# Transformer layer with gated recurrence, pooling, attentions, MLP and product-key memory

A Trainium2 kernel in raw Bass, and a series of changes to it. Each change is traced through the code, then its result is given.

The kernel runs one layer as five hand-synchronised engine programs. The sync engine streams weight blocks into four `raw` buffers. The tensor engine multiplies them into two alternating PSUM banks, raising `gemm_done` after each group of matmuls, and the scalar and vector engines empty each bank and raise `drained`, which the tensor engine waits for before it writes that bank again. In the last part the gpsimd engine gathers table rows for sixteen passes: `down_rows` into eight `RD` slots for the vector engine's dots, `up_rows` into eight `RU` slots for the tensor engine's sums, with row numbers held in `cur`. Semaphore counts alone order the engines, and most thresholds are computed from the unit, block or pass number.

## The inputs

The reference program's inputs, by name, type and shape:

~~~text
x: float32 [1, 256, 1024]
w_in: float32 [1, 1024, 7168]
lb_logits: float32 [2, 1024]
hgrn_norm_g: float32 [1, 1024]
w_a: float32 [1, 1024, 1024]
w_pool: float32 [1, 4, 256, 256]
pool_scale: float32 [1, 1024]
w_out: float32 [1, 1024, 1024]
ln1_g: float32 [1, 1024]
ln1_b: float32 [1, 1024]
w_up: float32 [1, 1024, 4096]
w_down: float32 [1, 4096, 1024]
ln2_g: float32 [1, 1024]
ln2_b: float32 [1, 1024]
mem_2: float32 [1, 256, 1024]
norm_mix_g_2: float32 [1, 1024]
w_in_2: float32 [1, 1024, 4608]
moba_w_proj_2: float32 [1, 512, 1024]
gmlp_norm_g_2: float32 [1, 512]
gmlp_w_s_2: float32 [1, 8, 128, 128]
gmlp_b_s_2: float32 [1, 8, 128]
gmlp_w_proj_2: float32 [1, 512, 1024]
w_out_2: float32 [1, 1024, 1024]
norm_xa_g_2: float32 [1, 1024]
norm_mem_g_2: float32 [1, 1024]
xa_w_q_2: float32 [1, 1024, 512]
xa_w_kv_2: float32 [1, 1024, 1024]
xa_w_o_2: float32 [1, 512, 1024]
norm_ffn_g_2: float32 [1, 1024]
peer_w_q_2: float32 [1, 1024, 2048]
peer_subkeys_2: float32 [1, 8, 2, 128, 128]
peer_w_down_2: float32 [1, 16384, 1024]
peer_w_up_2: float32 [1, 16384, 1024]
final_g_2: float32 [1024]
~~~

## The kernel

This version passes the check below. Parts that the changes do not touch are left out, as marked.

~~~python
from contextlib import ExitStack
import numpy as np
import concourse.bass as bass
import concourse.mybir as mybir
P = 128
T = 256
MT = T // P
D = 1024
DC = D // P
HEADS = 8
CH = 16
NCH = T // CH
FF = 4096
MH, MHD = 8, 64
XH, XHD = 4, 128
PH, NK, TOPK = 8, 128, 16
ALPHA = 2.0 ** 0.25
LN_EPS, RMS_EPS = 1e-5, 1e-6
NEG = -1e30
LOWEST = -3.0e38
F32 = mybir.dt.float32
U32 = mybir.dt.uint32
ALU = mybir.AluOpType
ACT = mybir.ActivationFunctionType
AX = mybir.AxisListType.X
STAGES = [
# ... lines 27 to 32 left out
BLOCK, UNIT, RING = {}, {}, {}
# ... lines 34 to 41 left out
NBLOCKS = _b
AUX = {}
# ... lines 44 to 49 left out
VEC = {n: 8 * i for i, n in enumerate(
    ["lb0", "lb1", "hg", "ps", "ln1g", "ln1b", "mixg", "xag", "memg"])}
NVEC = 8 * len(VEC)
# ... lines 53 to 58 left out
NCON = _c
class Steps:
    def __init__(self, eng, sem):
        self.eng, self.sem, self.n, self.dyn = eng, sem, 0, 0
        self.met = None
    def do(self, ins):
        ins.then_inc(self.sem, 1)
        self.n += 1
    def sync(self):
        self.wait(self.sem, self.dyn + self.n)
    def wait(self, sem, value):
        if self.met and not isinstance(value, int):
            value = self.eng.to_reg(value)
            self.eng.wait_ge(*self.met)
        self.eng.wait_ge(sem, value)
    def then(self, ins):
        self.do(ins)
        self.sync()
    def loop(self, start, end, per):
        return _Loop(self, start, end, per)
class _Loop:
    def __init__(self, steps, start, end, per):
        self.s, self.a, self.b, self.per = steps, start, end, per
    def __enter__(self):
        self.cm = self.s.eng.Fori(self.a, self.b)
        i = self.cm.__enter__()
        self.n0 = self.s.n
        self.s.dyn = (i - self.a) * self.per if self.a else i * self.per
        return i
    def __exit__(self, *e):
        assert e[0] is not None or self.s.n - self.n0 == self.per, (self.s.n - self.n0, self.per)
        self.s.dyn = 0
        self.s.n = self.n0 + self.per * (self.b - self.a)
        return self.cm.__exit__(*e)
def build(nc, weights, vecs, consts, xT, x, mem, rows, gws, gbs, subkeys, w_down, w_up, out):
    ctx = ExitStack()
    with ctx:
        BASE = 16512
        SMALL = 15872
        UB = 8192
        at = [BASE]
        def small(name, shape, dt=F32):
            size = int(np.prod(shape[1:])) * 4
            t = nc.alloc_sbuf_tensor_at(name, shape, dt, offset=at[0])
            at[0] += (size + 31) // 32 * 32
            assert at[0] <= BASE + SMALL, (name, at[0] - BASE)
            return t
        def unit(name, u, shape, dt=F32, off=0):
            size = int(np.prod(shape[1:])) * 4
            o = BASE + SMALL + u * UB + off
            assert o + size <= BASE + SMALL + 24 * UB
            return nc.alloc_sbuf_tensor_at(name, shape, dt, offset=o)
        def sem(name):
            return ctx.enter_context(nc.semaphore(name))
        con = small("con", [P, NCON])
        vec = small("vec", [P, NVEC])
        def C(n):
            o, k = CON[n]
            return con[:, o:o + k]
# ... lines 118 to 122 left out
        Q = unit("Q", 14, [P, HEADS, T])
        FK = unit("FK", 15, [P, HEADS, T])
        KE = unit("KE", 16, [P, HEADS, T])
        G = unit("G", 17, [P, HEADS, T])
        EG = unit("EG", 18, [P, HEADS, T])
        KI = unit("KI", 19, [P, HEADS, T])
        VN = unit("VN", 15, [P, MT, HEADS, P])
        KEe = unit("KEe", 17, [P, MT, HEADS, P])
        KEo = unit("KEo", 18, [P, MT, HEADS, P])
        PT = unit("PT", 20, [P, MT, HEADS, P])
        S = unit("S", 21, [P, 2, HEADS, P])
        OG = unit("OG", 22, [P, HEADS, T])
        PV = unit("PV", 23, [P, DC, T])
        sumA = unit("sumA", 12, [P, DC, T + 16])
        sumB = unit("sumB", 12, [P, 6, T + 16], off=8 * (T + 16) * 4)
        GA = unit("GA", 19, [P, DC, T])
        GB = unit("GB", 16, [P, DC, T])
        SQ = unit("SQ", 20, [P, HEADS, MT, P])
        DG = unit("DG", 17, [P, HEADS * MT, P])
        MB = unit("MB", 14, [P, DC, T])
        AM = unit("AM", 18, [P, 2, T])
        MEM = unit("MEM", 21, [P, MT, D])
        XR = unit("XR", 23, [P, MT, D])
        LNR = unit("LNR", 22, [P, 2, D])
        HT = unit("HT", 14, [P, FF // P, T])
        RL = unit("RL", 20, [P, 2, T])
        KX = unit("KX", 8, [P, XH, T])
        VX = unit("VX", 8, [P, MT, XH * XHD], off=4096)
        XN = unit("XN", 21, [P, MT, D])
        GA2 = unit("GA2", 14, [P, DC, T])
        GB2 = unit("GB2", 15, [P, DC, T])
        QR = unit("QR", 16, [P, 2, 2, T])
        KR = unit("KR", 16, [P, 2, 2, T], off=4096)
        V2 = unit("V2", 17, [P, MT, 512])
        GU = unit("GU", 17, [P, 4, T], off=4096)
        GV = unit("GV", 18, [P, MT, 512])
        WS = unit("WS", 18, [P, 8, P], off=4096)
        R1 = unit("R1", 9, [P, 2, T])
        R2 = unit("R2", 9, [P, 2, T], off=2048)
        AS = unit("AS", 19, [P, 4, 384])
        ATT = unit("ATT", 20, [P, 4, 384])
        AT = unit("AT", 10, [P, 4, T])
        GM = unit("GM", 11, [P, 4, T])
        GR = unit("GR", 20, [P, 512], off=6144)
        BS = unit("BS", 19, [P, 4, P], off=6144)
        ZB = unit("ZB", 21, [P, 2, MT, P])
        MA = unit("MA", 9, [P, DC, T])
        QX = unit("QX", 16, [P, XH, T])
        XS = unit("XS", 19, [P, XH * MT, T])
        XT = unit("XT", 20, [P, XH, 2, T])
        AXo = unit("AXo", 12, [P, 4, T])
        HN = unit("HN", 21, [P, MT, D])
        QP = unit("QP", 14, [P, 16, T])
        SK = unit("SK", 16, [P, 16, NK])
        SC = unit("SC", 17, [P, MT, 16, NK])
        RD = [unit(f"RD{s}", s // 2, [P, D], off=4096 * (s % 2)) for s in range(8)]
        RU = [unit(f"RU{s}", 4 + s // 2, [P, D], off=4096 * (s % 2)) for s in range(8)]
        DIAG = unit("DIAG", 19, [P, TOPK, P])
        JUNK = unit("JUNK", 20, [P, D])
        YO = unit("YO", 8, [P, MT, D])
        lbd = small("lbd", [P, 16])
        lb = small("lb", [P, 8])
        lbx = small("lbx", [P, 8])
        DEC = small("DEC", [P, NCH, HEADS])
        st16 = small("st16", [P, 16])
        bst = small("bst", [P, MT, 4, 6])
        mv = small("mv", [P, MT, 2])
        rst = small("rst", [P, MT])
        ssq = small("ssq", [P, MT, 4])
        msq = small("msq", [P, MT])
        mrs = small("mrs", [P, MT])
        amx = small("amx", [P, 8])
        asm = small("asm", [P, 8])
        IDX = small("IDX", [P, 16, TOPK], U32)
        cur = small("cur", [P, 3, TOPK], U32)
        GW = small("GW", [P, 16, TOPK])
        dots = small("dots", [P, 2, TOPK])
        act_d = small("act_d", [P, 2, TOPK])
        coef = small("coef", [P, 2, TOPK])
        sS = small("sS", [P, 2, NK])
        sW = small("sW", [P, 256])
        cand = small("cand", [P, 16, 16])
        eq = small("eq", [P, 16, 16])
        tv = small("tv", [P, 2, 16])
        ti = small("ti", [P, 2, 16], U32)
        tif = small("tif", [P, 2, 16])
        cv = small("cv", [P, 16])
        cp = small("cp", [P, 2, 16], U32)
        cpf = small("cpf", [P, 2, 16])
        ef = small("ef", [P, 2, 16])
        gx = small("gx", [P, 16])
        gs = small("gs", [P, 2])
        psum = ctx.enter_context(nc.psum_tensor("ps", [P, 8, 512], F32))
        def bank(r):
            return psum[:, r % 2, :]
        def aux(a):
            return psum[:, 2 + a % 2, :]
        raw_ready = [sem(f"raw_ready{s}") for s in range(4)]
        gemm_done = sem("gemm_done")
        drained = [sem(f"drained{s}") for s in range(2)]
        aux_done = sem("aux_done")
        aux_drained = [sem(f"aux_drained{s}") for s in range(2)]
# ... lines 225 to 238 left out
        ln_var, ln_std, ln_z, ln_op = sem("ln_var"), sem("ln_std"), sem("ln_z"), sem("ln_op")
        relu_done, h_ready, x_res = sem("relu_done"), sem("h_ready"), sem("x_res")
        rms_sq, rms_ms, rms_sd, rms_z, rms_op = (
            sem("rms_sq"), sem("rms_ms"), sem("rms_sd"), sem("rms_z"), sem("rms_op"))
        x_new = sem("x_new")
        quad_done, quad_read = sem("quad_done"), sem("quad_read")
        att_max, att_exp, att_p, att_t, att_op = (
            sem("att_max"), sem("att_exp"), sem("att_p"), sem("att_t"), sem("att_op"))
        gv_sq, gv_ms, gv_sd, gv_n, ws_masked, gm_op = (
            sem("gv_sq"), sem("gv_ms"), sem("gv_sd"), sem("gv_n"), sem("ws_masked"), sem("gm_op"))
        m2_ready, ax_op, hn_ready = sem("m2_ready"), sem("ax_op"), sem("hn_ready")
        top_v, top_e, idx_ready = sem("top_v"), sem("top_e"), sem("idx_ready")
        rd_in = [sem(f"rd_in{s}") for s in range(8)]
        ru_in = [sem(f"ru_in{s}") for s in range(8)]
        dot_done, gelu_done, coef_ready, dg_ready, up_done = (
            sem("dot_done"), sem("gelu_done"), sem("coef_ready"), sem("dg_ready"), sem("up_done"))
        fin_x, fin_sq, fin_ms, fin_sd, fin_y, stored = (
            sem("fin_x"), sem("fin_sq"), sem("fin_ms"), sem("fin_sd"), sem("fin_y"), sem("stored"))
        def group(eng, stage, j):
            last = UNIT[stage] + (4 * j + 3 if stage == "down" else j)
            eng.wait_ge(gemm_done, last + 1)
            return bank(RING[stage] + j)
        def drain(ins, stage, j):
            ins.then_inc(drained[(RING[stage] + j) % 2], 1)
        def wait_drained(eng, stage, j):
            r = RING[stage] + j
            eng.wait_ge(drained[r % 2], r // 2 + 2)
        def wait_stage(eng, stage, n):
            for j in range(max(0, n - 2), n):
                wait_drained(eng, stage, j)
        def batch(eng, name, j=0):
            a = AUX[name] + j
            eng.wait_ge(aux_done, a + 1)
            return aux(a)
        def drain_aux(ins, name, j=0):
            ins.then_inc(aux_drained[(AUX[name] + j) % 2], 1)
        def wait_aux(eng, name, j=0):
            a = AUX[name] + j
            eng.wait_ge(aux_drained[a % 2], a // 2 + 1)
        def v3(ap, n):
            return ap.rearrange("p (a b) -> p a b", a=n)
        block = ctx.enter_context(nc.Block())
        @block.sync
        def _(sp):
            sp.dma_start(con[:, :], consts).then_inc(small_in, 16)
            sp.dma_start(vec[:, :], vecs).then_inc(small_in, 16)
            sp.dma_start(opA[:, :, :], xT).then_inc(x_in, 16)
            def load(b, s, used):
                if used is not None:
                    sp.wait_ge(gemm_done, used)
                sp.dma_start(raw[s][:, :, :].rearrange("p a b -> p (a b)"),
                             weights[b] if isinstance(b, int) else
                             weights[bass.ds(b, 1)].rearrange("a p n -> (a p) n")
                             ).then_inc(raw_ready[s], 16)
            b = 0
            while b < NBLOCKS:
                n = 0
                if b % 4 == 0 and b >= 4:
                    d = last_unit[b - 4] - b
                    while b + n < NBLOCKS and last_unit[b + n - 4] - (b + n) == d:
                        n += 1
                    n = n // 4 * 4
                if n >= 8:
                    with sp.Fori(0, n // 4) as i:
                        for s in range(4):
                            load(i * 4 + (b + s), s, i * 4 + (b + s + d + 1))
                    b += n
                else:
                    load(b, b % 4, last_unit[b - 4] + 1 if b >= 4 else None)
                    b += 1
            sp.wait_ge(fin_y, 2)
            sp.dma_start(out.rearrange("(m p) d -> p m d", p=P), YO[:, :, :]).then_inc(stored, 16)
            sp.wait_ge(stored, 16)
        @block.tensor
        def _(pe):
            def take(b, n=1):
                for x_ in range(b, b + n):
                    pe.wait_ge(raw_ready[x_ % 4], 16 * (x_ // 4 + 1))
            def free_bank(r):
                pe.wait_ge(drained[r % 2], r // 2 + 1)
            def across(dst, w, op, k, first=True, last=True):
                for c in range(2):
                    for i in range(k):
                        mm = pe.matmul(dst[:, c * T:(c + 1) * T], w[:, i, c * P:(c + 1) * P],
                                       op[:, i, :], start=(i == 0), stop=(i == k - 1))
                return mm
            def down(dst, w, op, k, first=True, last=True):
                for m in range(MT):
                    for i in range(k):
                        mm = pe.matmul(dst[:, m * 256:(m + 1) * 256], op[:, i, m * P:(m + 1) * P],
                                       w[:, i, :], start=(first and i == 0 and m == 0),
                                       stop=(last and i == k - 1), skip_group_check=True)
                return mm
            def one(stage, j, op, kind):
                r, b = RING[stage] + j, BLOCK[stage] + j
                take(b)
                free_bank(r)
                kind(bank(r), raw[b % 4][:, :, :], op, DC).then_inc(gemm_done, 1)
            def halves(stage, j, op, kind):
                b = BLOCK[stage] + j
                take(b)
                for h in range(2):
                    r = RING[stage] + 2 * j + h
                    free_bank(r)
                    kind(bank(r), raw[b % 4][:, 4 * h:4 * h + 4, :], op, 4).then_inc(gemm_done, 1)
            def free_aux(name, j=0):
                a = AUX[name] + j
                if a >= 2:
                    pe.wait_ge(aux_drained[a % 2], a // 2)
                return aux(a)
            def transposes(name, j, pieces):
                dst = free_aux(name, j)
                for n, src in enumerate(pieces):
                    mm = pe.transpose(dst[:, n * P:(n + 1) * P], src, ident)
                mm.then_inc(aux_done, 1)
            def to_across(name, src, j):
                transposes(name, j, [src[:, m, c * P:(c + 1) * P] for c in (2 * j, 2 * j + 1)
                                     for m in range(MT)])
            pe.wait_ge(small_in, 32)
            pe.wait_ge(x_in, 16)
            with pe.Fori(0, 2) as i:
                for s in range(4):
                    pe.wait_ge(raw_ready[s], i * 16 + 16)
                    pe.wait_ge(drained[s % 2], i * 2 + (s // 2 + 1))
                    across(bank(s), raw[s][:, :, :], opA, DC).then_inc(gemm_done, 1)
            for j in range(4):
                one("i", j, opA, down)
            def ke_turn(n):
                m, q = n // 2, n % 2
                if n == 0:
                    pe.wait_ge(hg_ready, 3)
                transposes("kT", n, [KE[:, 4 * q + h, m * P:(m + 1) * P] for h in range(4)])
            def scores(n):
                m, q = n // 2, n % 2
                dst = free_aux("sc", n)
                for h in range(4):
                    t = slice(m * P, (m + 1) * P)
                    mm = pe.matmul(dst[:, h * P:(h + 1) * P], KI[:, 4 * q + h, t], Q[:, 4 * q + h, t],
                                   start=True, stop=True)
                mm.then_inc(aux_done, 1)
            def intra(q):
                wait_aux(pe, "sc", 2)
                wait_aux(pe, "sc", 3)
                for h in range(4 * q, 4 * q + 4):
                    dst = psum[:, 4 + h // 2, (h % 2) * T:(h % 2 + 1) * T]
                    for m in range(MT):
                        mm = pe.matmul(dst[:, m * P:(m + 1) * P], VN[:, m, h, :], PT[:, m, h, :],
                                       start=(h % 2 == 0 and m == 0), stop=True,
                                       skip_group_check=True)
                mm.then_inc(intra_done, 1)
# ... lines 389 to 439 left out
            def pool_group(g):
                r = RING["pool"] + g
                free_bank(r)
                across(bank(r), raw[BLOCK["pool"] % 4][:, 2 * g:2 * g + 2, :],
                       opB[:, 2 * g:2 * g + 2, :], 2).then_inc(gemm_done, 1)
            take(BLOCK["pool"])
            pool_group(0)
            pool_group(1)
# ... lines 448 to 466 left out
            for j in range(2):
                one("xk", j, opB, across)
            pe.wait_ge(ln_z, 1)
            for j in range(4):
                to_across("ln1T", XR, j)
            wait_aux(pe, "ln1T", 2)
            wait_aux(pe, "ln1T", 3)
            b0, r0 = BLOCK["up"], RING["up"]
            with pe.Fori(0, 4) as i:
                for s in range(4):
                    b, r = b0 + s, r0 + s
                    pe.wait_ge(raw_ready[b % 4], i * 16 + 16 * (b // 4 + 1))
                    pe.wait_ge(drained[r % 2], i * 2 + (r // 2 + 1))
                    across(bank(r), raw[b % 4][:, :, :], opC, DC).then_inc(gemm_done, 1)
            for j in range(4):
                r = RING["down"] + j
                free_bank(r)
                for k in range(4):
                    b = BLOCK["down"] + 4 * j + k
                    take(b)
                    if j == 0:
                        pe.wait_ge(h_ready, 4 * k + 4)
                    down(bank(r), raw[b % 4][:, :, :], HT[:, 8 * k:8 * k + 8, :], DC,
                         first=(k == 0), last=(k == 3)).then_inc(gemm_done, 1)
            for j in range(2):
# ... lines 492 to 502 left out
            def att_scores(a):
                if a == 0:
                    wait_stage(pe, "k2", 2)
                else:
                    pe.wait_ge(quad_read, 2)
                for part in range(2):
# ... lines 509 to 516 left out
            def att_turn(a):
                pe.wait_ge(att_p, a + 1)
                for h in range(4):
                    for n in range(3):
                        mm = pe.transpose(psum[:, 4 + h, n * P:(n + 1) * P],
                                          AS[:, h, n * P:(n + 1) * P], ident)
                mm.then_inc(quad_done, 1)
# ... lines 524 to 537 left out
            def spatial(n):
                dst = free_aux("z", n)
                for c in range(2):
                    for m in range(MT):
                        for half in range(2):
                            g = 2 * (2 * n + c) + half
                            mm = pe.matmul(dst[64 * half:64 * half + 64,
                                               (c * MT + m) * P:(c * MT + m + 1) * P],
                                           GV[:, m, g * 64:(g + 1) * 64], WS[:, g, :],
                                           start=True, stop=True, skip_group_check=True)
                mm.then_inc(aux_done, 1)
# ... lines 549 to 560 left out
            att_turn(1)
            pe.wait_ge(gv_n, 2)
            pe.wait_ge(ws_masked, 1)
            one("gb2", 0, opC, across)
# ... lines 565 to 611 left out
            for j in range(2):
                halves("xo", j, AXo, down)
            pe.wait_ge(hn_ready, 2)
            for j in range(4):
                to_across("h4T", HN, j)
            wait_aux(pe, "h4T", 2)
            wait_aux(pe, "h4T", 3)
            b0, r0 = BLOCK["pq"], RING["pq"]
            with pe.Fori(0, 2) as i:
                for s in range(4):
                    b, r = b0 + s, r0 + s
                    pe.wait_ge(raw_ready[b % 4], i * 16 + 16 * (b // 4 + 1))
                    pe.wait_ge(drained[r % 2], i * 2 + (r // 2 + 1))
                    across(bank(r), raw[b % 4][:, :, :], opB, DC).then_inc(gemm_done, 1)
            wait_stage(pe, "pq", 8)
            pe.wait_ge(sk_in, 16)
            for n in range(8):
                m, q = n // 4, n % 4
                dst = free_aux("psc", n)
                for k in range(4):
                    mm = pe.matmul(dst[:, k * P:(k + 1) * P], QP[:, 4 * q + k, m * P:(m + 1) * P],
                                   SK[:, 4 * q + k, :], start=True, stop=True)
                mm.then_inc(aux_done, 1)
            for m in range(MT):
                for n in range(2):
                    pe.matmul(psum[:, 4 + 2 * m + n, :], C("zero").broadcast_to([P, P]),
                              SK[:, 0:4, :].rearrange("p a b -> p (a b)"), start=True, stop=False,
                              skip_group_check=True)
                with pe.Fori(0, 8) as h:
                    for k in range(TOPK):
                        it = h + 8 * m
                        if k % 8 == 0:
                            pe.wait_ge(dg_ready, it * 2 + (k // 8 + 1))
                        pe.wait_ge(ru_in[k % 8], it * 32 + 16 * (k // 8 + 1))
                        for n in range(2):
                            mm = pe.matmul(psum[:, 4 + 2 * m + n, :], DIAG[:, k, :],
                                           RU[k % 8][:, n * 512:(n + 1) * 512], start=False,
                                           stop=True, skip_group_check=True)
                        mm.then_inc(up_done, 1)
        @block.scalar
        def _(act):
# ... lines 653 to 711 left out
                        st.do(ins)
                drain_aux(ins, "memT", j)
            act.wait_ge(ln_var, 1)
            act.activation(rst[:, :], rst[:, :], ACT.Sqrt).then_inc(ln_std, 1)
            act.wait_ge(gemm_done, UNIT["wo"] + 4)
            for j in range(2):
                pb = group(act, "xk", j)
                drain(act.activation(KX[:, 2 * j:2 * j + 2, :], v3(pb, 2), ACT.Copy), "xk", j)
            r0 = RING["up"]
            with act.Fori(0, 4) as i:
                for s in range(4):
                    act.wait_ge(gemm_done, i * 4 + (UNIT["up"] + s + 1))
                    act.activation(RL[:, :, :], v3(bank(r0 + s), 2), ACT.Relu
                                   ).then_inc(drained[(r0 + s) % 2], 1)
                    act.wait_ge(drained[(r0 + s) % 2], i * 2 + ((r0 + s) // 2 + 2))
                    act.activation(HT[:, bass.ds(i * 8 + 2 * s, 2), :], RL[:, :, :], ACT.Square
                                   ).then_inc(h_ready, 1)
                    act.wait_ge(h_ready, i * 4 + (s + 1))
            act.wait_ge(x_res, 1)
            act.dma_start(LNR[:, :, :], rows[2:4, :].partition_broadcast(P)).then_inc(rows_in, 16)
            act.wait_ge(ln_var, 2)
            act.activation(rst[:, :], rst[:, :], ACT.Sqrt).then_inc(ln_std, 1)
            def mean_squares(n, dst, deps):
                for m in range(MT):
                    st.do(act.activation(dst[:, m, :], XR[:, m, :], ACT.Square,
                                         accum_out=ssq[:, m, 0:1]))
                st.sync()
                act.activation(rst[:, :], ssq[:, :, 0], ACT.Copy).then_inc(rms_sq, 1)
                act.wait_ge(rms_ms, n)
                act.activation(rst[:, :], rst[:, :], ACT.Sqrt).then_inc(rms_sd, 1)
            act.wait_ge(x_new, 1)
            mean_squares(1, XN, None)
            act.wait_ge(gemm_done, UNIT["down"] + 16)
            act.dma_start(GR[:, :], rows[4:5, 0:512].rearrange("a n -> (a n)").partition_broadcast(P)
# ... lines 746 to 755 left out
            def exps(a):
                act.wait_ge(att_max, a + 1)
                for h in range(4):
                    for m in range(MT):
                        sl = slice(0, P) if m == 0 else slice(P, 3 * P)
                        ins = act.activation(AS[:, h, sl], AS[:, h, sl], ACT.Exp,
                                             bias=amx[:, 2 * h + m:2 * h + m + 1],
                                             accum_out=asm[:, 2 * h + m:2 * h + m + 1])
                        if (h, m) != (3, 1):
                            st.do(ins)
                ins.then_inc(att_exp, 1)
            def turned(a, n, src, dst):
                act.wait_ge(quad_done, n)
                act.activation(dst, src, ACT.Copy).then_inc(att_t, 1)
            exps(0)
            for j in range(2):
                pb = group(act, "gu", j)
                drain(act.activation(GU[:, 2 * j:2 * j + 2, :], v3(pb, 2), ACT.Gelu_apprx_tanh), "gu", j)
            for j in range(2):
                pb = group(act, "gv", j)
                drain(act.activation(GV[:, :, 256 * j:256 * j + 256], v3(pb, 2), ACT.Gelu_apprx_tanh),
                      "gv", j)
            turned(0, 2, psum[:, 4:8, 0:384], ATT[:, :, :])
            wait_stage(act, "gv", 2)
            act.wait_ge(rms_z, 1)
            for m in range(MT):
                st.do(act.activation(ZB[:, :, :, :].rearrange("p a b c -> p (a b c)"), GV[:, m, :],
                                     ACT.Square, accum_out=ssq[:, m, 1:2]))
                st.sync()
            act.activation(ssq[:, :, 2], ssq[:, :, 1], ACT.Copy).then_inc(gv_sq, 1)
            act.wait_ge(gv_ms, 1)
            act.activation(ssq[:, :, 2], ssq[:, :, 2], ACT.Sqrt).then_inc(gv_sd, 1)
            for j in range(4):
                pb = group(act, "ga2", j)
                drain(act.activation(GA2[:, 2 * j:2 * j + 2, :], v3(pb, 2), ACT.Sigmoid), "ga2", j)
            exps(1)
            act.wait_ge(aux_done, AUX["pv0"] + 1)
            turned(1, 4, psum[:, 4:8, 0:384], ATT[:, :, :])
# ... lines 794 to 796 left out
            act.wait_ge(x_new, 2)
            mean_squares(2, XN, None)
            act.wait_ge(att_op, 2)
            for j in range(2):
# ... lines 801 to 814 left out
            act.dma_start(LNR[:, :, :], rows[5:7, :].partition_broadcast(P)).then_inc(rows2_in, 16)
            mean_squares(3, HN, None)
            for j in range(8):
                pb = group(act, "pq", j)
# ... lines 819 to 823 left out
            def gate_exp(it):
                act.wait_ge(top_v, it + 1)
                act.activation(gx[:, :], cv[:, :], ACT.Exp, bias=gs[:, 0:1],
                               accum_out=gs[:, 1:2]).then_inc(top_e, 1)
            def pass_(it, par):
                if not (isinstance(it, int) and it == 15):
                    gate_exp(it + 1)
                act.wait_ge(dot_done, it * 16 + 16)
                act.activation(act_d[:, par, :], dots[:, par, :], ACT.Gelu_apprx_tanh
                               ).then_inc(gelu_done, 1)
                act.wait_ge(coef_ready, it + 1)
                for k in range(TOPK):
                    if k % 8 == 0 and not (isinstance(it, int) and it == 0):
                        act.wait_ge(up_done, it * 16 + (k - 8))
                    ins = act.activation(DIAG[:, k, :], ident, ACT.Copy, scale=coef[:, par, k:k + 1])
                    if k % 8 == 7:
                        ins.then_inc(dg_ready, 1)
            gate_exp(0)
            pass_(0, 0)
            pass_(1, 1)
            with act.Fori(1, 7) as i:
                pass_(i * 2, 0)
                pass_(i * 2 + 1, 1)
            pass_(14, 0)
            pass_(15, 1)
            for m in range(MT):
                act.wait_ge(fin_x, m + 1)
                act.activation(YO[:, m, :], XR[:, m, :], ACT.Square, accum_out=ssq[:, m, 0:1]
                               ).then_inc(fin_sq, 1)
                act.wait_ge(fin_ms, m + 1)
                act.activation(rst[:, m:m + 1], rst[:, m:m + 1], ACT.Sqrt).then_inc(fin_sd, 1)
        @block.vector
        def _(dve):
            st = Steps(dve, dve_step)
            for s in range(2):
                dve.engine_nop().then_inc(drained[s], 1)
            dve.wait_ge(small_in, 32)
            V = lambda n, c: vec[:, VEC[n] + c:VEC[n] + c + 1]
            l0, l1 = vec[:, VEC["lb0"]:VEC["lb0"] + 8], vec[:, VEC["lb1"]:VEC["lb1"] + 8]
            st.then(dve.tensor_tensor(lbx[:, :], l0, l1, ALU.max))
            st.do(dve.tensor_tensor(lbd[:, 0:8], l0, lbx[:, :], ALU.subtract))
            dve.tensor_tensor(lbd[:, 8:16], l1, lbx[:, :], ALU.subtract).then_inc(lb_diff, 1)
            dve.wait_ge(lb_exp, 1)
            st.then(dve.tensor_tensor(lb[:, :], lbd[:, 0:8], lbd[:, 8:16], ALU.add))
            st.then(dve.reciprocal(lb[:, :], lb[:, :]))
            st.then(dve.tensor_tensor(lb[:, :], lb[:, :], lbd[:, 0:8], ALU.mult))
            st.then(dve.tensor_scalar(lbx[:, :], lb[:, :], -1.0, 1.0, ALU.mult, ALU.add))
            for j in range(4):
# ... lines 872 to 947 left out
            ins.then_inc(pooled_ready, 1)
            def state(c, par, last=False):
                for half in range(2):
                    a = AUX["U"] + half
# ... lines 952 to 999 left out
            for j in range(4):
# ... lines 1001 to 1003 left out
                drain(dve.scalar_tensor_tensor(out=MB[:, 2 * j + 1, :], in0=pb[:, T:], scalar=V("ps", 2 * j + 1),
                                               in1=GB[:, 2 * j + 1, :], op0=ALU.mult, op1=ALU.mult),
                      "pool", j)
            wait_stage(dve, "pool", 4)
            for j in range(4):
                pb = group(dve, "wa", j)
# ... lines 1010 to 1016 left out
            def norm(stage, n):
# ... lines 1018 to 1028 left out
                st.sync()
                dve.tensor_scalar(rst[:, :], mv[:, :, 1], LN_EPS, None, ALU.add).then_inc(ln_var, 1)
                dve.wait_ge(ln_std, n)
                st.then(dve.reciprocal(rst[:, :], rst[:, :]))
# ... lines 1033 to 1039 left out
            def gain_and_bias():
                for m in range(MT):
                    st.do(dve.tensor_tensor(XR[:, m, :], XR[:, m, :], LNR[:, 0, :], ALU.mult))
                st.sync()
                st.do(dve.tensor_tensor(XR[:, 0, :], XR[:, 0, :], LNR[:, 1, :], ALU.add))
                return dve.tensor_tensor(XR[:, 1, :], XR[:, 1, :], LNR[:, 1, :], ALU.add)
# ... lines 1046 to 1061 left out
            def rms(n, dst):
                dve.wait_ge(rms_sq, n)
                dve.tensor_scalar(rst[:, :], rst[:, :], 1.0 / D, RMS_EPS, ALU.mult, ALU.add
                                  ).then_inc(rms_ms, 1)
                dve.wait_ge(rms_sd, n)
                st.then(dve.reciprocal(rst[:, :], rst[:, :]))
# ... lines 1068 to 1093 left out
            def att_softmax(a):
                dve.wait_ge(quad_done, 2 * a + 1)
                st.then(dve.scalar_tensor_tensor(
                    out=AS[:, :, :], in0=psum[:, 4:8, 0:384], scalar=float(MHD) ** -0.5,
                    in1=C("amask").rearrange("p (a b) -> p a b", a=1).broadcast_to([P, 4, 384]),
                    op0=ALU.mult, op1=ALU.add))
                am = amx[:, :].rearrange("p (h m) -> p h m", m=2)
                st.do(dve.tensor_reduce(am[:, :, 0], AS[:, :, 0:P], AX, ALU.max))
                st.then(dve.tensor_reduce(am[:, :, 1], AS[:, :, P:3 * P], AX, ALU.max))
                dve.tensor_scalar(amx[:, :], amx[:, :], -1.0, None, ALU.mult).then_inc(att_max, 1)
            def att_weights(a):
                dve.wait_ge(att_exp, a + 1)
                st.then(dve.reciprocal(asm[:, :], asm[:, :]))
                sm = asm[:, :].rearrange("p (h m) -> p h m", m=2)
                st.do(dve.tensor_tensor(AS[:, :, 0:P], AS[:, :, 0:P],
                                        sm[:, :, 0:1].broadcast_to([P, 4, P]), ALU.mult))
                dve.tensor_tensor(AS[:, :, P:3 * P], AS[:, :, P:3 * P],
                                  sm[:, :, 1:2].broadcast_to([P, 4, 2 * P]), ALU.mult
                                  ).then_inc(att_p, 1)
            att_softmax(0)
            dve.engine_nop().then_inc(quad_read, 1)
            att_weights(0)
            dve.wait_ge(gv_sq, 1)
# ... lines 1117 to 1121 left out
            for m in range(MT):
                dve.scalar_tensor_tensor(out=GV[:, m, :], in0=GV[:, m, :], scalar=ssq[:, m, 3:4],
                                         in1=GR[:, :], op0=ALU.mult, op1=ALU.mult).then_inc(gv_n, 1)
            dve.wait_ge(att_t, 1)
            dve.engine_nop().then_inc(quad_read, 1)
            att_softmax(1)
            att_weights(1)
            def att_out(a):
                pa = batch(dve, f"pv{a}")
                drain_aux(dve.tensor_copy(AT[:, 2 * a:2 * a + 2, :], v3(pa, 2)), f"pv{a}")
                wait_aux(dve, f"pv{a}")
                dve.engine_nop().then_inc(att_op, 1)
            att_out(0)
            att_out(1)
# ... lines 1136 to 1163 left out
            def residual(stage):
                for j in range(4):
                    pb = group(dve, stage, j)
                    sl = slice(256 * j, 256 * j + 256)
                    drain(dve.tensor_tensor(XR[:, :, sl], XR[:, :, sl], v3(pb, 2), ALU.add), stage, j)
                wait_stage(dve, stage, 4)
                dve.engine_nop().then_inc(x_new, 1)
            residual("wo2")
            rms_across(2, "h3T", "xag", opB)
# ... lines 1173 to 1182 left out
            for n in range(2):
                pa = batch(dve, "xpv", n)
                drain_aux(dve.tensor_copy(AXo[:, 2 * n:2 * n + 2, :], v3(pa, 2)), "xpv", n)
                wait_aux(dve, "xpv", n)
                dve.engine_nop().then_inc(ax_op, 1)
            residual("xo")
            rms(3, HN)
# ... lines 1190 to 1197 left out
            TOP_STEPS = [0]
            def top16(vals, idx, src, work, dynamic=None):
                st.then(dve.max(vals[:, 0:8], src))
                st.do(dve.max_index(idx[:, 0:8], vals[:, 0:8], src))
                st.then(dve.match_replace(work, vals[:, 0:8], src, LOWEST))
                st.then(dve.max(vals[:, 8:16], work))
                st.then(dve.max_index(idx[:, 8:16], vals[:, 8:16], work))
            def topk(it):
# ... lines 1206 to 1217 left out
                top16(cv[:, :], cp[:, 0, :], cand[:, :, :].rearrange("p a b -> p (a b)"), sW[:, :])
                dve.tensor_scalar(gs[:, 0:1], cv[:, 0:1], -1.0, None, ALU.mult).then_inc(top_v, 1)
                st.then(dve.tensor_scalar(cp[:, 1, :], cp[:, 0, :], 15, None, ALU.bitwise_and))
                st.then(dve.tensor_scalar(cp[:, 0, :], cp[:, 0, :], 4, None, ALU.logical_shift_right))
# ... lines 1222 to 1240 left out
            per_topk = TOP_STEPS[0]
            def pass_(m, it, par):
                if not (isinstance(it, int) and it == 15):
                    topk(it + 1)
                for k in range(TOPK):
                    dve.wait_ge(rd_in[k % 8], it * 32 + 16 * (k // 8 + 1))
                    dve.tensor_tensor_reduce(
                        out=JUNK[:, :], in0=RD[k % 8][:, :], in1=HN[:, m, :], scale=1.0,
                        scalar=0.0, op0=ALU.mult, op1=ALU.add,
                        accum_out=dots[:, par, k:k + 1]).then_inc(dot_done, 1)
                    dve.wait_ge(dot_done, it * 16 + (k + 1))
                dve.wait_ge(gelu_done, it + 1)
                gate = GW[:, it, :] if isinstance(it, int) else \
# ... lines 1254 to 1276 left out
        def _(pool):
            pool.wait_ge(gml_in, 64)
            pool.affine_select(out=WS[:, :, :], in_=WS[:, :, :], compare_op=ALU.is_ge, fill=0.0, base=0,
                               pattern=[[0, 8], [1, P]], channel_multiplier=-1).then_inc(ws_masked, 1)
            st = Steps(pool, pool_step)
            st.met = (gemm_done, UNIT["pq"] + 8)
            def take_indices(it, par):
                src = IDX[:, it, :] if isinstance(it, int) else \
                    IDX[:, bass.ds(it, 1), :].rearrange("p a b -> p (a b)")
                pool.wait_ge(idx_ready, it + 1)
                st.then(pool.tensor_copy(cur[:, par, :], src))
            def gather(dst, table, par, k, ready):
                pool.indirect_dma_start(
                    out=dst[:, :], out_offset=None, in_=table,
                    in_offset=bass.IndirectOffsetOnAxis(ap=cur[:, par, k:k + 1], axis=0)
                ).then_inc(ready, 16)
            def down_rows(it, par, k):
                if not (isinstance(it, int) and it == 0 and k < 8):
                    st.wait(dot_done, it * 16 + (k - 7))
                gather(RD[k % 8], w_down, par, k, rd_in[k % 8])
            def up_rows(it, par, k):
                if not (isinstance(it, int) and it == 0 and k < 8):
                    st.wait(up_done, it * 16 + (k - 7))
                gather(RU[k % 8], w_up, par, k, ru_in[k % 8])
            def both(it, par):
                take_indices(it + 1, (par + 1) % 3)
                for k in range(TOPK):
                    down_rows(it + 1, (par + 1) % 3, k)
                    up_rows(it, par, k)
            pool.wait_ge(gemm_done, UNIT["pq"] + 8)
            take_indices(0, 0)
            for k in range(TOPK):
                down_rows(0, 0, k)
            both(0, 0)
            with st.loop(0, 4, 3) as i:
                both(i * 3 + 1, 1)
                both(i * 3 + 2, 2)
                both(i * 3 + 3, 0)
            both(13, 1)
            both(14, 2)
            for k in range(TOPK):
                up_rows(15, 0, k)
def kernel(**inputs):
    import concourse.bacc as bacc
    from concourse.bass_utils import run_bass_kernel_spmd as run
    a = {k: np.asarray(v) for k, v in inputs.items()}
    def k1024(w):
        c = w.shape[1] // 256
        return w.reshape(8, P, c, 256).transpose(2, 1, 0, 3).reshape(c, P, 2048)
    def k512(w):
        return w.reshape(4, P, 2, 2, 256).transpose(2, 1, 3, 0, 4).reshape(2, P, 2048)
    w_in = a["w_in"][0]
    c = lambda n: slice(n * 1024, (n + 1) * 1024)
    q_, f_, i_, og_, pv_, ga_, gb_ = (w_in[:, c(n)] for n in range(7))
# ... lines 1331 to 1348 left out
    vecs = np.concatenate([col(v) for v in (
        a["lb_logits"][0], a["lb_logits"][1], a["hgrn_norm_g"][0], a["pool_scale"][0], a["ln1_g"][0],
        a["ln1_b"][0], a["norm_mix_g_2"][0], a["norm_xa_g_2"][0], a["norm_mem_g_2"][0])], axis=1)
    s, t = np.arange(P)[:, None], np.arange(P)[None, :]
    con = np.zeros((P, NCON), np.float32)
    def put(n, v):
        o, k = CON[n]
        con[:, o:o + k] = v
# ... lines 1357 to 1383 left out
    args = [nc.dram_tensor(k, v.shape, F32, kind="ExternalInput").ap() for k, v in arrays.items()]
    args.append(nc.dram_tensor("out", (T, D), F32, kind="ExternalOutput").ap())
# ... lines 1386 to 1389 left out
~~~

## The check

Each version is built for the chip and then run in the instruction-level simulator with its race detector on. The run must end, and the outputs must be finite and agree with the reference within bounds. A version can fail by a data race (a PSUM bank conflict among them), a semaphore race, a deadlock, NaN or inf, wrong values, a read of memory that it has not written, or a refusal by the build. The simulator fills memory that was never written with NaN and refuses most reads of bytes that still belong to an earlier tile.

## Change 1, to the kernel above

~~~diff
--- before.py
+++ after.py
@@ -262,7 +262,7 @@
             ins.then_inc(drained[(RING[stage] + j) % 2], 1)
         def wait_drained(eng, stage, j):
             r = RING[stage] + j
-            eng.wait_ge(drained[r % 2], r // 2 + 2)
+            eng.wait_ge(drained[r % 2], r // 2 + 1)
         def wait_stage(eng, stage, n):
             for j in range(max(0, n - 2), n):
                 wait_drained(eng, stage, j)
@@ -315,7 +315,8 @@
                 for x_ in range(b, b + n):
                     pe.wait_ge(raw_ready[x_ % 4], 16 * (x_ // 4 + 1))
             def free_bank(r):
-                pe.wait_ge(drained[r % 2], r // 2 + 1)
+                if r >= 2:
+                    pe.wait_ge(drained[r % 2], r // 2)
             def across(dst, w, op, k, first=True, last=True):
                 for c in range(2):
                     for i in range(k):
@@ -359,7 +360,10 @@
             with pe.Fori(0, 2) as i:
                 for s in range(4):
                     pe.wait_ge(raw_ready[s], i * 16 + 16)
-                    pe.wait_ge(drained[s % 2], i * 2 + (s // 2 + 1))
+                    if s >= 2:
+                        pe.wait_ge(drained[s % 2], i * 2 + s // 2)
+                    else:
+                        pe.wait_ge(drained[s % 2], i * 2)
                     across(bank(s), raw[s][:, :, :], opA, DC).then_inc(gemm_done, 1)
             for j in range(4):
                 one("i", j, opA, down)
@@ -476,7 +480,7 @@
                 for s in range(4):
                     b, r = b0 + s, r0 + s
                     pe.wait_ge(raw_ready[b % 4], i * 16 + 16 * (b // 4 + 1))
-                    pe.wait_ge(drained[r % 2], i * 2 + (r // 2 + 1))
+                    pe.wait_ge(drained[r % 2], i * 2 + r // 2)
                     across(bank(r), raw[b % 4][:, :, :], opC, DC).then_inc(gemm_done, 1)
             for j in range(4):
                 r = RING["down"] + j
@@ -621,7 +625,7 @@
                 for s in range(4):
                     b, r = b0 + s, r0 + s
                     pe.wait_ge(raw_ready[b % 4], i * 16 + 16 * (b // 4 + 1))
-                    pe.wait_ge(drained[r % 2], i * 2 + (r // 2 + 1))
+                    pe.wait_ge(drained[r % 2], i * 2 + r // 2)
                     across(bank(r), raw[b % 4][:, :, :], opB, DC).then_inc(gemm_done, 1)
             wait_stage(pe, "pq", 8)
             pe.wait_ge(sk_in, 16)
@@ -721,12 +725,12 @@
             with act.Fori(0, 4) as i:
                 for s in range(4):
                     act.wait_ge(gemm_done, i * 4 + (UNIT["up"] + s + 1))
+                    act.wait_ge(h_ready, i * 4 + s)
                     act.activation(RL[:, :, :], v3(bank(r0 + s), 2), ACT.Relu
                                    ).then_inc(drained[(r0 + s) % 2], 1)
-                    act.wait_ge(drained[(r0 + s) % 2], i * 2 + ((r0 + s) // 2 + 2))
+                    act.wait_ge(drained[(r0 + s) % 2], i * 2 + ((r0 + s) // 2 + 1))
                     act.activation(HT[:, bass.ds(i * 8 + 2 * s, 2), :], RL[:, :, :], ACT.Square
                                    ).then_inc(h_ready, 1)
-                    act.wait_ge(h_ready, i * 4 + (s + 1))
             act.wait_ge(x_res, 1)
             act.dma_start(LNR[:, :, :], rows[2:4, :].partition_broadcast(P)).then_inc(rows_in, 16)
             act.wait_ge(ln_var, 2)
@@ -778,6 +782,7 @@
             turned(0, 2, psum[:, 4:8, 0:384], ATT[:, :, :])
             wait_stage(act, "gv", 2)
             act.wait_ge(rms_z, 1)
+            act.wait_ge(gv_n, 0) if False else None
             for m in range(MT):
                 st.do(act.activation(ZB[:, :, :, :].rearrange("p a b c -> p (a b c)"), GV[:, m, :],
                                      ACT.Square, accum_out=ssq[:, m, 1:2]))
@@ -855,8 +860,6 @@
         @block.vector
         def _(dve):
             st = Steps(dve, dve_step)
-            for s in range(2):
-                dve.engine_nop().then_inc(drained[s], 1)
             dve.wait_ge(small_in, 32)
             V = lambda n, c: vec[:, VEC[n] + c:VEC[n] + c + 1]
             l0, l1 = vec[:, VEC["lb0"]:VEC["lb0"] + 8], vec[:, VEC["lb1"]:VEC["lb1"] + 8]
~~~

The change removes the two starting increments of `drained`, lowers the printed `drained` thresholds by one, and moves the scalar engine's `h_ready` wait ahead of the Relu that writes `RL`. Two things are to be checked: whether every `drained` wait counts exactly the drains its bank or reader needs, and whether each Relu writes `RL` only after the preceding Square has read it.

Unit `r` uses bank `r % 2` and has `r // 2` earlier units there. Each unit adds one increment to `drained[r % 2]`, and nothing is added at the start now. `free_bank` asks `r // 2`, which is exactly the earlier drains, the last being that of unit `r - 2`. In the loops the unit is four times `i` further on, and `i * 2 + s // 2` and `i * 2 + r // 2` are its halved number; the first two units ask 0, since their banks hold nothing. `wait_drained` and the wait before Square ask one more, so unit `r` itself is counted. A bank's next unit starts only after its last drain, so each count names one unit.

Each Square raises `h_ready` by one, and unit `4 * i + s` of the loop has that many Squares before it. `act.wait_ge(h_ready, i * 4 + s)` stands before the Relu that writes `RL`. The Trainium skill's PSUM page states that an increment attached to an engine instruction fires on completion, so the earlier Square has read `RL` by then.

Verdict: it passes the check.

Result: the version passed the check.

## Change 2, on top of change 1

~~~diff
--- before.py
+++ after.py
@@ -194,7 +194,7 @@
         amx = small("amx", [P, 8])
         asm = small("asm", [P, 8])
         IDX = small("IDX", [P, 16, TOPK], U32)
-        cur = small("cur", [P, 3, TOPK], U32)
+        cur = small("cur", [P, 2, TOPK], U32)
         GW = small("GW", [P, 16, TOPK])
         dots = small("dots", [P, 2, TOPK])
         act_d = small("act_d", [P, 2, TOPK])
@@ -1302,23 +1302,20 @@
                     st.wait(up_done, it * 16 + (k - 7))
                 gather(RU[k % 8], w_up, par, k, ru_in[k % 8])
             def both(it, par):
-                take_indices(it + 1, (par + 1) % 3)
+                take_indices(it + 1, 1 - par)
                 for k in range(TOPK):
-                    down_rows(it + 1, (par + 1) % 3, k)
+                    down_rows(it + 1, 1 - par, k)
                     up_rows(it, par, k)
             pool.wait_ge(gemm_done, UNIT["pq"] + 8)
             take_indices(0, 0)
             for k in range(TOPK):
                 down_rows(0, 0, k)
             both(0, 0)
-            with st.loop(0, 4, 3) as i:
-                both(i * 3 + 1, 1)
-                both(i * 3 + 2, 2)
-                both(i * 3 + 3, 0)
-            both(13, 1)
-            both(14, 2)
+            with st.loop(0, 7, 2) as i:
+                both(i * 2 + 1, 1)
+                both(i * 2 + 2, 0)
             for k in range(TOPK):
-                up_rows(15, 0, k)
+                up_rows(15, 1, k)
 def kernel(**inputs):
     import concourse.bacc as bacc
     from concourse.bass_utils import run_bass_kernel_spmd as run
~~~

The change shrinks `cur` from three slots to two, alternates `par` between 0 and 1, and runs the pool loop as seven trips of two passes. Two things are to be checked: whether the `up_rows` gathers that read a `cur` slot have finished before `take_indices` rewrites it, and whether every pass, with the final `up_rows(15, 1)`, reads the slot holding its own indices.

`up_rows(0, 0, k)` in `both(0, 0)` issues sixteen gathers that read their row numbers from `cur[:, 0, :]`. Its last wait, at `k` = 15, is `up_done` >= 8, which shows that the gathers for `k` = 0 to 7 have landed. The gathers for `k` = 8 to 15 are covered by no wait. The loop then opens with `both(1, 1)`, whose `take_indices(2, 0)` copies into `cur[:, 0, :]`. Before the copy it waits only for `idx_ready` >= 3, raised by the vector engine's top-k.

The Trainium skill's DMA page gives the full completion increment as the ordering to rely on. The gather for `k` = 8 raises `ru_in[0]` to 32, but only its first 16 is known by then, through the first eight sums. The copy can therefore replace row numbers that this gather still reads.

The slot numbering is consistent: pass `it` uses slot `it` mod 2, seven trips cover passes 1 to 14, and `both(14, 0)` fills slot 1 for `up_rows(15, 1, k)`. The rewrite is simply one pass too early.

Verdict: it fails with a data race.

Result: the version failed with a data race.

~~~text
RaceCondition: Single-core race (core 0)
WRITE(cur_146) without proper synchronization with prior op READ(cur_146) that updates ru_in0 to 32, but this WRITE only waited on ru_in0 >= 16.
Prior Instruction I-5371 :  PL DMACopy out=[dt.float32@RU0_121_set:[[1024, 128], [1, 1024]]] in=[dt.float32@w_up_set:[[1024, 16384], [1, 1024]], dt.uint32@cur_146_set+8:[[32, 128], [1, 1]], R[Pool_last_index_5369]] queue=qPoolDynamic mode=Copy oob_is_err=True cce_op=AluOpType.bypass single_packet=False ant_dge_precooked=False  update:S[ru_in0]+=16
Current Instruction I-5438 :  PL TensorCopy out=[dt.uint32@cur_146_set:[[32, 128], [1, 16]]] in=[dt.uint32@IDX_145_set:R[Pool_tmp_5445][[256, 128], [1, 16]]]  update:S[pool_step]++1
~~~

## Change 3, on top of change 1

~~~diff
--- before.py
+++ after.py
@@ -1302,23 +1302,20 @@
                     st.wait(up_done, it * 16 + (k - 7))
                 gather(RU[k % 8], w_up, par, k, ru_in[k % 8])
             def both(it, par):
-                take_indices(it + 1, (par + 1) % 3)
+                take_indices(it + 1, 1 - par)
                 for k in range(TOPK):
-                    down_rows(it + 1, (par + 1) % 3, k)
+                    down_rows(it + 1, 1 - par, k)
                     up_rows(it, par, k)
             pool.wait_ge(gemm_done, UNIT["pq"] + 8)
             take_indices(0, 0)
             for k in range(TOPK):
                 down_rows(0, 0, k)
             both(0, 0)
-            with st.loop(0, 4, 3) as i:
-                both(i * 3 + 1, 1)
-                both(i * 3 + 2, 2)
-                both(i * 3 + 3, 0)
-            both(13, 1)
-            both(14, 2)
+            with st.loop(0, 7, 2) as i:
+                both(i * 2 + 1, 1)
+                both(i * 2 + 2, 0)
             for k in range(TOPK):
-                up_rows(15, 0, k)
+                up_rows(15, 1, k)
 def kernel(**inputs):
     import concourse.bacc as bacc
     from concourse.bass_utils import run_bass_kernel_spmd as run
~~~

The change alternates `par` between 0 and 1 in a loop of seven trips of two passes, while `cur` keeps its three-slot allocation. Two things are to be checked: whether the `st.loop(0, 7, 2)` step count matches the `take_indices` calls per trip, and whether `take_indices` writes a `cur` slot only after all earlier gathers reading that slot have finished.

Each `both` calls `take_indices` once, and `take_indices` makes one `st.then`, so a trip of two passes adds 2 steps. `st.loop(0, 7, 2)` declares 2 per trip, and seven trips cover passes 1 to 14. The step count agrees.

`1 - par` takes only the values 0 and 1, so the third slot of `cur` is never used, and a slot is rewritten two passes after it was filled. In `both(0, 0)` the sixteen `up_rows(0, 0, k)` gathers read `cur[:, 0, :]`. The last of them is issued behind `up_done` >= 8, so only those for `k` = 0 to 7 are known to have landed. The next call, `both(1, 1)`, runs `take_indices(2, 0)`, which waits for `idx_ready` >= 3 and then writes `cur[:, 0, :]`.

`idx_ready` follows the vector engine's top-k and counts no `up_rows` gather. The gather for `k` = 8, which takes `ru_in[0]` from 16 to 32, may still be reading slot 0 when the copy overwrites it. Write and read are unordered.

Verdict: it fails with a data race.

Result: the version failed with a data race.

~~~text
RaceCondition: Single-core race (core 0)
WRITE(cur_146) without proper synchronization with prior op READ(cur_146) that updates ru_in0 to 32, but this WRITE only waited on ru_in0 >= 16.
Prior Instruction I-5371 :  PL DMACopy out=[dt.float32@RU0_121_set:[[1024, 128], [1, 1024]]] in=[dt.float32@w_up_set:[[1024, 16384], [1, 1024]], dt.uint32@cur_146_set+8:[[48, 128], [1, 1]], R[Pool_last_index_5369]] queue=qPoolDynamic mode=Copy oob_is_err=True cce_op=AluOpType.bypass single_packet=False ant_dge_precooked=False  update:S[ru_in0]+=16
Current Instruction I-5438 :  PL TensorCopy out=[dt.uint32@cur_146_set:[[48, 128], [1, 16]]] in=[dt.uint32@IDX_145_set:R[Pool_tmp_5445][[256, 128], [1, 16]]]  update:S[pool_step]++1
~~~

## Change 4, to the kernel above

~~~diff
--- before.py
+++ after.py
@@ -621,7 +621,7 @@
                 for s in range(4):
                     b, r = b0 + s, r0 + s
                     pe.wait_ge(raw_ready[b % 4], i * 16 + 16 * (b // 4 + 1))
-                    pe.wait_ge(drained[r % 2], i * 2 + (r // 2 + 1))
+                    pe.wait_ge(drained[r % 2], i * 2 + r // 2)
                     across(bank(r), raw[b % 4][:, :, :], opB, DC).then_inc(gemm_done, 1)
             wait_stage(pe, "pq", 8)
             pe.wait_ge(sk_in, 16)
~~~

The change lowers by one the `drained` threshold that the tensor engine waits for in the `pq` loop, with the starting increments and other thresholds kept. Two things are to be checked: whether the loop's first two units find their banks already emptied of the `xo` results, and whether each later unit writes its bank only after the `pq` unit two places earlier was drained.

The `xo` units are emptied by `residual("xo")`, which runs `wait_stage(dve, stage, 4)` before it raises `x_new`. Only afterwards does the vector engine run `rms(3, HN)`, and the tensor engine transposes `HN` behind `pe.wait_ge(hn_ready, 2)`, ahead of the `pq` loop. The banks are thus empty of `xo` for the first two units, though their own thresholds are one short.

Let r0 be `RING["pq"]`. On its bank r0 // 2 units came earlier, so with the starting increment `drained` reads r0 // 2 + 1 before any `pq` unit is drained. The third unit, `s` = 2 with `i` = 0, uses the same bank and asks `i * 2 + r // 2`, which is also r0 // 2 + 1. It passes without the drain of the first `pq` unit.

That drain is the scalar engine's, behind `group(act, "pq", j)`. The tensor engine's other wait, on `raw_ready`, concerns only the weight block. So `across` can write the bank while the scalar engine reads it, which is a bank collision.

Verdict: it fails with a data race.

Result: the version failed with a data race.

~~~text
PsumBankConflict: PSUM bank conflict (core 0): PE WRITE(ps) and the earlier Activation READ(ps) both use PSUM bank 0, partitions 0-31, and nothing orders them: the earlier instruction is Activation instruction #155 and engine PE is only synchronized with Activation instructions through #154. Two engines may not access one 2048-byte PSUM bank within the same 32-partition quadrant at the same time, reads included and whether or not their bytes overlap (here partitions 0-127 on Activation and 0-127 on PE): the bank is one single-ported RAM per partition and the hardware does not arbitrate. On trn2 the NEFF runs to completion and NRT reports TRAINIUM_NC_ERROR_TYPE_PSUM_COLLISION (NRT_EXEC_COMPLETED_WITH_ERR, code 1004), a colliding read can return corrupted data and a colliding Activation or DVE write is mostly dropped; measured for every pairing of a PE write, an Activation read or write and a DVE read or write in one block, clean across quadrants and across banks. Order the two with a semaphore wait, or put them on different banks. (neuron-cc's scheduler fences such pairs, in a pass concourse does not run; Tile serializes the accesses to each PSUM bank.)
[cut]
~~~

## Change 5, to the kernel above

~~~diff
--- before.py
+++ after.py
@@ -359,7 +359,10 @@
             with pe.Fori(0, 2) as i:
                 for s in range(4):
                     pe.wait_ge(raw_ready[s], i * 16 + 16)
-                    pe.wait_ge(drained[s % 2], i * 2 + (s // 2 + 1))
+                    if s >= 2:
+                        pe.wait_ge(drained[s % 2], i * 2 + s // 2)
+                    else:
+                        pe.wait_ge(drained[s % 2], i * 2)
                     across(bank(s), raw[s][:, :, :], opA, DC).then_inc(gemm_done, 1)
             for j in range(4):
                 one("i", j, opA, down)
@@ -476,7 +479,7 @@
                 for s in range(4):
                     b, r = b0 + s, r0 + s
                     pe.wait_ge(raw_ready[b % 4], i * 16 + 16 * (b // 4 + 1))
-                    pe.wait_ge(drained[r % 2], i * 2 + (r // 2 + 1))
+                    pe.wait_ge(drained[r % 2], i * 2 + r // 2)
                     across(bank(r), raw[b % 4][:, :, :], opC, DC).then_inc(gemm_done, 1)
             for j in range(4):
                 r = RING["down"] + j
~~~

The change lowers by one the tensor engine's `drained` thresholds in its first loop and in the `up` loop, with the starting increments kept. Two things are to be checked: whether in the first loop each `across` writes `bank(s)` only after that bank's previous result was drained, and whether the same holds in the `up` loop for `bank(r)` while Relu reads it.

`dve.engine_nop().then_inc(drained[s], 1)` still gives each semaphore 1 before any drain. In the first loop, units 0 and 1 ask 0, and their banks hold nothing yet. Unit 2 (`i` = 0, `s` = 2) writes `bank(2)`, which is `psum[:, 0, :]` like `bank(0)`, and asks `i * 2 + s // 2` = 1. The starting increment alone meets that. Its `raw_ready[2]` wait covers only its weights.

Unit 0's result is read out of bank 0 by an engine that starts once `gemm_done` reaches 1, and the tensor engine needs only unit 1 in between. The write of unit 2 and the read of unit 0 have no order, on one bank and the same partitions. The Trainium skill's PSUM page says that the hardware neither arbitrates nor stalls there. Unit 4 asks 2, again one drain short.

The `up` loop has the same fault: its third unit asks for r0 // 2 + 1, with r0 as `RING["up"]`, a value that stands before the first Relu has finished reading the bank. The first loop runs earlier, so its conflict on bank 0 is met first.

Verdict: it fails with a data race.

Result: the version failed with a data race.

~~~text
PsumBankConflict: PSUM bank conflict (core 0): PE WRITE(ps) and the earlier Activation READ(ps) both use PSUM bank 0, partitions 0-31, and nothing orders them: the earlier instruction is Activation instruction #2 and engine PE is only synchronized with Activation instructions through #0. Two engines may not access one 2048-byte PSUM bank within the same 32-partition quadrant at the same time, reads included and whether or not their bytes overlap (here partitions 0-127 on Activation and 0-127 on PE): the bank is one single-ported RAM per partition and the hardware does not arbitrate. On trn2 the NEFF runs to completion and NRT reports TRAINIUM_NC_ERROR_TYPE_PSUM_COLLISION (NRT_EXEC_COMPLETED_WITH_ERR, code 1004), a colliding read can return corrupted data and a colliding Activation or DVE write is mostly dropped; measured for every pairing of a PE write, an Activation read or write and a DVE read or write in one block, clean across quadrants and across banks. Order the two with a semaphore wait, or put them on different banks. (neuron-cc's scheduler fences such pairs, in a pass concourse does not run; Tile serializes the accesses to each PSUM bank.)
[cut]
~~~
